# A change to a kernel

A Trainium2 kernel in Tile. Each change is traced through the code before it is run; then its result is given, and at the end why.

## The inputs

From the reference program:

~~~python
D_MODEL = 1024
BATCH = 1
SEQ = 512
DEPTH = 2
CTX_LEN = 256
GRID_W = 64
HEAD_DIM = 64
N_Q_HEADS = 8
N_KV_HEADS = 2
Q_PER_KV = N_Q_HEADS // N_KV_HEADS
ATTN_WIDTH = N_Q_HEADS * HEAD_DIM
KV_WIDTH = N_KV_HEADS * HEAD_DIM
WINDOW = 128
Q_BLOCK = 128
ROPE_BASE = 10000.0
ROPE_PAIRS_PER_AXIS = HEAD_DIM // 4
CONV_WIDTH = 256
CONV_K = 3
SSM_WIDTH = 256
SSM_GROUP = 16
SSM_GROUPS = SSM_WIDTH // SSM_GROUP
SSM_STATE = 64
MIX_WIDTH = ATTN_WIDTH + CONV_WIDTH + SSM_WIDTH
IN_WIDTH = ATTN_WIDTH + 2 * KV_WIDTH + 3 * CONV_WIDTH + SSM_WIDTH
D_FF = 4 * D_MODEL
N_MOD = 6
EPS = 1e-6
NEG_INF = -1e30
kernel_name = 'hybrid_dit_parallel_groups'
_drawn_inputs = setup_inputs
def setup_inputs(seed: int = 0) -> dict:
    key = jax.random.key(seed)
    ks = jax.random.split(key, 24)
    f32 = jnp.float32
    nrm = lambda k, shape, s: jax.random.normal(k, shape, f32) * s
    lam_im_base = jnp.pi * jnp.arange(SSM_STATE, dtype=f32)
    return {
        'x': nrm(ks[0], (BATCH, SEQ, D_MODEL), 1.0),
        'c': nrm(ks[1], (BATCH, D_MODEL), 1.0),
        'ctx': nrm(ks[2], (BATCH, CTX_LEN, D_MODEL), 1.0),
        'c_ctx': nrm(ks[3], (D_MODEL,), 1.0),
        'w_ada': nrm(ks[4], (DEPTH, D_MODEL, N_MOD * D_MODEL), 0.5 * D_MODEL ** -0.5),
        'b_ada': nrm(ks[5], (DEPTH, N_MOD * D_MODEL), 0.02),
        'norm_g': 1.0 + nrm(ks[6], (DEPTH, 4, D_MODEL), 0.02),
        'w_in': nrm(ks[7], (DEPTH, D_MODEL, IN_WIDTH), D_MODEL ** -0.5),
        'conv_w': nrm(ks[8], (DEPTH, CONV_K, CONV_WIDTH), CONV_K ** -0.5),
        'attn_sink': nrm(ks[9], (DEPTH, N_Q_HEADS), 0.5),
        'ssm_lam_re': -0.5 + nrm(ks[10], (DEPTH, 2, SSM_GROUPS, SSM_STATE), 0.01),
        'ssm_lam_im': lam_im_base + nrm(ks[11], (DEPTH, 2, SSM_GROUPS, SSM_STATE), 0.01),
        'ssm_log_dt': jax.random.uniform(ks[12], (DEPTH, 2, SSM_GROUPS), f32,
                                         minval=math.log(1e-3), maxval=math.log(1e-1)),
        'ssm_b_re': nrm(ks[13], (DEPTH, 2, SSM_GROUPS, SSM_STATE, SSM_GROUP), (2 * SSM_GROUP) ** -0.5),
        'ssm_b_im': nrm(ks[14], (DEPTH, 2, SSM_GROUPS, SSM_STATE, SSM_GROUP), (2 * SSM_GROUP) ** -0.5),
        'ssm_c_re': nrm(ks[15], (DEPTH, 2, SSM_GROUPS, SSM_GROUP, SSM_STATE), (2 * SSM_STATE) ** -0.5),
        'ssm_c_im': nrm(ks[16], (DEPTH, 2, SSM_GROUPS, SSM_GROUP, SSM_STATE), (2 * SSM_STATE) ** -0.5),
        'ssm_d': nrm(ks[17], (DEPTH, SSM_WIDTH), 1.0),
        'w_glu': nrm(ks[18], (DEPTH, SSM_WIDTH, SSM_WIDTH), SSM_WIDTH ** -0.5),
        'b_glu': nrm(ks[19], (DEPTH, SSM_WIDTH), 0.02),
        'w_out': nrm(ks[20], (DEPTH, MIX_WIDTH, D_MODEL), MIX_WIDTH ** -0.5),
        'w_mlp_in': nrm(ks[21], (DEPTH, D_MODEL, D_FF), D_MODEL ** -0.5),
        'w_mlp_out': nrm(ks[22], (DEPTH, D_FF, D_MODEL), D_FF ** -0.5),
    }
def setup_inputs(seed=0):
    import zlib
    import numpy as np
    out = dict(_drawn_inputs(seed))
    spreads = {}
    factors = {'norm_g': 2.816,
     'attn_sink': 64.0,
     'ssm_lam_re': 64.0,
     'ssm_lam_im': 34.744,
     'ssm_log_dt': 39.72,
     'ssm_b_re': 50.28,
     'ssm_b_im': 48.576,
     'ssm_c_re': 50.552,
     'ssm_c_im': 49.072,
     'b_glu': 64.0}
    for name, (base, spread) in spreads.items():
        noise = np.random.default_rng([zlib.crc32(name.encode()), seed]).standard_normal(out[name].shape)
        drawn = base * np.exp(spread * noise) if base else spread * noise
        out[name] = __import__('jax').numpy.asarray(drawn.astype(out[name].dtype))
    for name, factor in factors.items():
        out[name] = (out[name] * factor).astype(out[name].dtype)
    return out
~~~

## The kernel

This version passes the check below. Parts that the changes do not touch are left out, as marked.

~~~python
import numpy as np
from contextlib import ExitStack
import concourse.bass as bass
import concourse.tile as tile
from concourse import mybir
F32 = mybir.dt.float32
F32R = mybir.dt.float32r
BF16 = mybir.dt.bfloat16
I32 = mybir.dt.int32
AF = mybir.ActivationFunctionType
OP = mybir.AluOpType
AX = mybir.AxisListType
P = 128
D = 1024
NL = 512
NCX = 256
NT = NL + NCX
NEG = -1e30
MAGIC = 12582912.0
TS = 8
NCH = NT // TS
CCH = NCX // TS
LCH = NL // TS
def consts():
# ... lines 25 to 30 left out
    fr = (np.float32(10000.0) ** (-np.arange(16, dtype=np.float32) / np.float32(16))).astype(np.float32)
    ar, ac = row[:, None] * fr, col[:, None] * fr
    cos = np.concatenate([np.cos(ar), np.cos(ar), np.cos(ac), np.cos(ac)], 1)
    sin = np.concatenate([-np.sin(ar), np.sin(ar), -np.sin(ac), np.sin(ac)], 1)
    rope = np.stack([cos, sin], 1).astype(np.float32)
    rope = np.ascontiguousarray(rope.reshape(4, P, 2, 64).transpose(1, 0, 2, 3))
# ... lines 37 to 40 left out
    def pair(x):
        x = x.reshape(2, 2, 8, 2, *x.shape[3:])
        return np.moveaxis(x, (3, 4), (1, 2)).reshape(2, P, 2, 8, *x.shape[5:])
    def blocks(w, k):
        return w.reshape(2, -1, k, P, w.shape[2]).transpose(0, 1, 3, 2, 4).reshape(2, -1, P, k * w.shape[2])
    def cols(w):
        return w.reshape(2, 8, P, -1, P).transpose(0, 3, 2, 1, 4).reshape(2, -1, P, 1024)
    def ig(w, axis):
        s = w.shape
        return w.reshape(*s[:axis], 16, 16, *s[axis + 1:]).swapaxes(axis, axis + 1).reshape(s)
# ... lines 51 to 70 left out
def bc(ap, axis, n):
    return ap.unsqueeze(axis).to_broadcast(list(ap.shape[:axis]) + [n] + list(ap.shape[axis:]))
def ssm_params(E, a):
    nc, tc = E.nc, E.tc
    V = nc.vector
    cst = E.cst
    E.pw = cst.tile([P, 2, 32, 9], F32, name="ssm_pw")
    E.fz = cst.tile([P, 2, 32], F32, name="ssm_fz")
    E.w8 = cst.tile([P, 2, 32], F32, name="ssm_w8")
    E.r8 = cst.tile([P, 32], F32, name="ssm_r8")
    with tc.tile_pool(name="prm", bufs=1) as pool:
        cnt = [0]
        def new(dt=F32, shape=(P, 32)):
            cnt[0] += 1
            return pool.tile(list(shape), dt, name=f"prm{cnt[0]}")
        def tt(x, y, op, o=None):
            o = new() if o is None else o
            V.tensor_tensor(out=o, in0=x, in1=y, op=op)
            return o
        def ts(x, s1, op0, s2=None, op1=None, o=None):
            o = new() if o is None else o
            if s2 is None:
                V.tensor_scalar(out=o, in0=x, scalar1=s1, scalar2=None, op0=op0)
            else:
                V.tensor_scalar(out=o, in0=x, scalar1=s1, scalar2=s2, op0=op0, op1=op1)
            return o
        def stt(x, s, y, op0, op1, o=None):
            o = new() if o is None else o
            V.scalar_tensor_tensor(out=o, in0=x, scalar=s, in1=y, op0=op0, op1=op1)
            return o
        def mul(x, y, o=None):
            return tt(x, y, OP.mult, o)
        def add(x, y, o=None):
            return tt(x, y, OP.add, o)
        def sub(x, y, o=None):
            return tt(x, y, OP.subtract, o)
        def rnd(x, s):
            t = ts(x, s, OP.mult, MAGIC, OP.add)
            return ts(t, MAGIC, OP.subtract)
        def horner(r, cs):
            q = ts(r, cs[0], OP.mult)
            for c in cs[1:]:
                q = stt(q, c, r, OP.add, OP.mult)
            return q
        def pow2(kf):
            b = ts(kf, 127.0, OP.add)
            i = new(I32)
            V.tensor_copy(i, b)
            j = new(I32)
            V.tensor_scalar(out=j, in0=i, scalar1=23, scalar2=None, op0=OP.logical_shift_left)
            return j.bitcast(F32)
        def exp(x):
            x = ts(x, 126.0, OP.min, -126.0, OP.max)
            kf = rnd(x, 1.4426950408889634)
            r = stt(kf, -0.693359375, x, OP.mult, OP.add)
            r = stt(kf, 2.12194440e-4, r, OP.mult, OP.add)
            q = horner(r, [1 / 5040, 1 / 720, 1 / 120, 1 / 24, 1 / 6, 0.5, 1.0])
            p = ts(q, 1.0, OP.add)
            k1 = rnd(kf, 0.5)
            k2 = sub(kf, k1)
            return mul(mul(p, pow2(k1)), pow2(k2))
        def sincos(t):
            n = rnd(t, 0.6366197723675814)
            r = t
            rest = np.pi / 2
            for k in range(5):
                m = np.floor(np.log2(rest))
                part = np.floor(rest / 2.0 ** (m - 7)) * 2.0 ** (m - 7) if k < 4 else rest
                rest = rest - part
                r = stt(n, -float(part), r, OP.mult, OP.add)
            z = mul(r, r)
            q = ts(z, -1.9515295891e-4, OP.mult, 8.3321608736e-3, OP.add)
            q = mul(q, z)
            q = stt(q, -1.6666654611e-1, z, OP.add, OP.mult)
            s = stt(q, 1.0, r, OP.add, OP.mult)
            q = ts(z, 2.443315711809948e-5, OP.mult, -1.388731625493765e-3, OP.add)
            q = mul(q, z)
            q = stt(q, 4.166664568298827e-2, z, OP.add, OP.mult)
            q = stt(q, -0.5, z, OP.add, OP.mult)
            c = ts(q, 1.0, OP.add)
            ni = new(I32)
            V.tensor_copy(ni, n)
            n1 = ts(n, 1.0, OP.add)
            n1i = new(I32)
            V.tensor_copy(n1i, n1)
            def bit(v, m):
                b = new(I32)
                V.tensor_scalar(out=b, in0=v, scalar1=m, scalar2=None, op0=OP.bitwise_and)
                f = new()
                V.tensor_copy(f, b)
                return f
            odd = bit(ni, 1)
            even = ts(odd, -1.0, OP.mult, 1.0, OP.add)
            ss = ts(bit(ni, 2), -1.0, OP.mult, 1.0, OP.add)
            cs_ = ts(bit(n1i, 2), -1.0, OP.mult, 1.0, OP.add)
            so = mul(add(mul(s, even), mul(c, odd)), ss)
            co = mul(add(mul(c, even), mul(s, odd)), cs_)
            return so, co
        def cmul(ar, ai, br, bi, o_r, o_i, shape):
            t1, t2, t3, t4 = (new(shape=shape) for _ in range(4))
            mul(ar, br, t1)
            mul(ai, bi, t2)
            mul(ar, bi, t3)
            mul(ai, br, t4)
            sub(t1, t2, o_r)
            add(t3, t4, o_i)
        lp = new(shape=(P, 96))
        nc.sync.dma_start(lp, a["ssm_prm"])
        lr, li, ld = lp[:, 0:32], lp[:, 32:64], lp[:, 64:96]
        dt = exp(ld)
        r = exp(mul(lr, dt))
        sn, cs = sincos(mul(li, dt))
        pw = E.pw
        V.memset(pw[:, 0, :, 0], 1.0)
        V.memset(pw[:, 1, :, 0], 0.0)
        mul(r, cs, pw[:, 0, :, 1])
        mul(r, sn, pw[:, 1, :, 1])
        nre = ts(pw[:, 0, :, 1], 1.0, OP.subtract)
        mx = tt(ts(lr, -1.0, OP.mult), lr, OP.max)
        mi = tt(ts(li, -1.0, OP.mult), li, OP.max)
        mx = tt(mx, mi, OP.max)
        rn = new()
        V.reciprocal(rn, mx)
        ar, ai = mul(lr, rn), mul(li, rn)
        den = add(mul(ar, ar), mul(ai, ai))
        V.reciprocal(den, den)
        den = mul(den, rn)
        nai = ts(ai, -1.0, OP.mult)
        cr, ci = new(), new()
        cmul(nre, pw[:, 1, :, 1], ar, nai, cr, ci, (P, 32))
        mul(cr, den, E.fz[:, 0])
        mul(ci, den, E.fz[:, 1])
        done = 1
        for m in (1, 2, 4):
            def bcst(ap):
                return ap if m == 1 else bc(ap, 2, m)
            src = (lambda q: pw[:, q, :, 1:1 + m]) if m > 1 else (lambda q: pw[:, q, :, 1])
            dst = (lambda q: pw[:, q, :, m + 1:2 * m + 1]) if m > 1 else (lambda q: pw[:, q, :, 2])
            cmul(src(0), src(1), bcst(pw[:, 0, :, m]), bcst(pw[:, 1, :, m]), dst(0), dst(1),
                 (P, 32) if m == 1 else (P, 32, m))
        r2 = mul(r, r)
        r4 = mul(r2, r2)
        mul(r4, r4, E.r8)
        ur, ui = cs, sn
        for k in range(3):
            o_r, o_i = (E.w8[:, 0], E.w8[:, 1]) if k == 2 else (new(), new())
            cmul(ur, ui, ur, ui, o_r, o_i, (P, 32))
            ur, ui = o_r, o_i
def ssm_load(E, a, l):
    nc = E.nc
    S = Env()
    S.b = E.mp.tile([P, 2, 16, 16], F32, name="ssm_b", tag="T3", bufs=2)
    S.bb = E.mp.tile([P, 2, 16, 16], F32, name="ssm_bb", tag="ssm_bb", bufs=1)
    S.c = E.mp.tile([P, 2, 2, P], F32, name="ssm_c", tag="ssm_c", bufs=1)
    nc.sync.dma_start(S.b, a["ssm_b"][l])
    nc.sync.dma_start(S.c, a["ssm_c"][l])
    nc.vector.tensor_scalar(out=S.c[:, 1], in0=S.c[:, 1], scalar1=-1.0, scalar2=None, op0=OP.mult)
    lc = slice(l * 16, l * 16 + 16)
    fr, fi = bc(E.fz[:, 0, lc], 2, 16), bc(E.fz[:, 1, lc], 2, 16)
    t1 = E.mp.tile([P, 16, 16], F32, name="ssm_t", tag="tt", bufs=2)
    t2 = E.mp.tile([P, 16, 16], F32, name="ssm_t", tag="tt", bufs=2)
    V = nc.vector
    V.tensor_mul(t1, S.b[:, 0], fr)
    V.tensor_mul(t2, S.b[:, 1], fi)
    V.tensor_sub(S.bb[:, 0], t1, t2)
    t1 = E.mp.tile([P, 16, 16], F32, name="ssm_t", tag="tt", bufs=2)
    t2 = E.mp.tile([P, 16, 16], F32, name="ssm_t", tag="tt", bufs=2)
    V.tensor_mul(t1, S.b[:, 1], fr)
    V.tensor_mul(t2, S.b[:, 0], fi)
    V.tensor_add(S.bb[:, 1], t1, t2)
    S.dd = E.mp.tile([16, 16, 16], F32, name="ssm_dd", tag="ssm_dd", bufs=1)
    dv = a["ssm_d"][l].rearrange("(o g i) -> o g i", o=1, g=16)
    nc.sync.dma_start(S.dd, dv.to_broadcast([16, 16, 16]))
    V.tensor_mul(S.dd, S.dd, bc(E.ident[:16, :16], 1, 16))
    return S
def ssm_table(E, l, d, a0, na, tab):
    nc = E.nc
    V, G = nc.vector, nc.gpsimd
    c0 = (l * 2 + d) * 8 + a0
    cs = slice(c0, c0 + na)
    tb = tab if d == 0 else tab[:, :, :, ::-1]
    G.memset(tb[:, 0, :, 0:1], 1.0)
# ... lines 253 to 255 left out
    while m < NCH:
        n = min(m, NCH - m)
        wrb, wib = bc(wr, 2, n), bc(wi, 2, n)
        t1 = E.mp.tile([P, 8, 32], F32, name="ssm_tt", tag="tt", bufs=2)[:, :na, :n]
        t2 = E.mp.tile([P, 8, 32], F32, name="ssm_tt", tag="tt", bufs=2)[:, :na, :n]
        ar, ai = tb[:, 0, :, 0:n], tb[:, 1, :, 0:n]
        o_r, o_i = tb[:, 0, :, m:m + n], tb[:, 1, :, m:m + n]
        V.tensor_mul(o_r, ar, wrb)
        G.tensor_mul(t1, ai, wib)
        V.tensor_sub(o_r, o_r, t1)
        G.tensor_mul(o_i, ar, wib)
        G.tensor_mul(t2, ai, wrb)
        V.tensor_add(o_i, o_i, t2)
        m *= 2
        if m < NCH:
            nw = E.mp.tile([P, 4, 8], F32, name="ssm_w", tag="ssm_w", bufs=2)[:, :, :na]
# ... lines 272 to 276 left out
def ssm_mats(E, S, l, half):
    nc = E.nc
    V, G = nc.vector, nc.gpsimd
    U = {}
    cb = E.mp.tile([P, 2, 2, 4, 2, 16], F32, name="ssm_cb", tag="ssm_cb", bufs=1)
# ... lines 282 to 287 left out
    for d in range(2):
# ... lines 289 to 295 left out
        sl = slice(0, 8) if d == 0 else slice(7, None, -1)
        pr, pi = bc(E.pw[:, 0, cs, sl], 3, 16), bc(E.pw[:, 1, cs, sl], 3, 16)
        br, bi = bc(S.bb[:, 0, bs], 2, 8), bc(S.bb[:, 1, bs], 2, 8)
        def cm(o_r, o_i, xr, xi, yr, yi, neg):
            t = E.mp.tile([P, 4, 8, 16], F32, name="ssm_m", tag="T3", bufs=2)
            V.tensor_mul(o_r, xr, yr)
            G.tensor_mul(t, xi, yi)
            V.tensor_sub(o_r, o_r, t)
            t = E.mp.tile([P, 4, 8, 16], F32, name="ssm_m", tag="T3", bufs=2)
            G.tensor_mul(o_i, xr, yi)
            G.tensor_mul(t, xi, yr)
            V.tensor_add(o_i, o_i, t) if not neg else V.tensor_sub(o_i, t, o_i)
        cm(x[:, 0], x[:, 1], pr, pi, br, bi, False)
        u.x = x
        xt = E.mp.tile([P, 2, 4, P], F32, name="ssm_xt", tag="B4", bufs=E.nb4)
        for q in range(2):
            pt = E.pt(E.ps)
            for k in range(4):
                nc.tensor.transpose(pt[:, k * P:(k + 1) * P], x[:, q, k].rearrange("p m j -> p (m j)"), E.ident)
            E.copy(xt[:, q].rearrange("p k c -> p (k c)"), pt)
        u.xt = xt
    for d in range(2):
        pk = E.pt(E.ps)
        for k in range(4):
            ok = pk[:, k * 32:(k + 1) * 32]
# ... lines 321 to 332 left out
                                 skip_group_check=True)
                nc.tensor.matmul(pk[:16, k * 32:(k + 1) * 32], yy[:, 1, k, 7], ri, start=False, stop=True,
                                 skip_group_check=True)
        ks = E.mp.tile([P, 16, 8], F32, name="ssm_k", tag="ssm_k", bufs=2)
        E.copy(ks, pk[:, :P].rearrange("p (g i) -> p i g", i=16))
        st = E.strips[l]
        if d == 0:
            V.tensor_add(ks[:16], ks[:16], S.dd[:, half * 8:half * 8 + 8].rearrange("j g i -> j i g"))
            E.bdma(st[7:15, :, half].rearrange("m j c -> (m j) c"), ks.rearrange("p i g -> p (i g)"))
        else:
            E.bdma(st[0:7, :, half].rearrange("m j c -> (m j) c"), ks[:112].rearrange("p i g -> p (i g)"))
    return U
def ssm_tm(E, l, half):
    tm = E.mp.tile([P, P, 8], F32, name="ssm_tm", tag="ssm_tm", bufs=1)
    st = E.strips[l]
    E.bdma(tm.rearrange("p (t i) g -> p t (i g)", t=8),
           bass.AP(tensor=st.tensor, offset=st.offset + half * P, ap=[[256, P], [4096, 8], [1, P]]))
    return tm
def ssm_spill(E):
    nc = E.nc
    E.sp_t = E.tc.dram_tile([2, P, 2, 8, NCH], F32, name="sp_t")
    E.sp_x = E.tc.dram_tile([2, 2, P, 1024], F32, name="sp_x")
    E.sp_o = E.tc.dram_tile([2, 2, P, 1024], F32, name="sp_o")
    S = ssm_load(E, E.a, 1)
    yield
    for half in range(2):
        U = ssm_mats(E, S, 1, half)
# ... lines 360 to 366 left out
        for d in range(2):
            a0 = half * 4
            tab = E.mp.tile([P, 2, 4, NCH], F32, name="ssm_tab", tag="B4", bufs=E.nb4)
# ... lines 370 to 372 left out
def ssm_fill(E, half):
    U = {}
    for d in range(2):
        u = U[d] = Env()
        c0 = (2 + d) * 8 + half * 4
        u.cs = slice(c0, c0 + 4)
        u.xt = E.mp.tile([P, 2, 4, P], F32, name="ssm_xt", tag="B4", bufs=E.nb4)
        E.bdma(u.xt.rearrange("p q k c -> p (q k c)"), E.sp_x[half, d])
    for d in range(2):
        U[d].o = E.mp.tile([P, 2, 4, 8, 16], F32, name="ssm_o", tag="B4", bufs=E.nb4)
        E.bdma(U[d].o.rearrange("p q k t i -> p (q k t i)"), E.sp_o[half, d])
    return U
def ssm_out_mat(E, S, u, half, d):
    nc = E.nc
    V, G = nc.vector, nc.gpsimd
    cs = u.cs
    sl = slice(1, 9) if d == 0 else slice(8, 0, -1)
    pr, pi = bc(E.pw[:, 0, cs, sl], 3, 16), bc(E.pw[:, 1, cs, sl], 3, 16)
    pn = slice(half * 64, half * 64 + 64)
    cr = bc(S.c[:, 0, d, pn].rearrange("p (a i) -> p a i", i=16), 2, 8)
    ci = bc(S.c[:, 1, d, pn].rearrange("p (a i) -> p a i", i=16), 2, 8)
    o = E.mp.tile([P, 2, 4, 8, 16], F32, name="ssm_o", tag="B4", bufs=E.nb4)
    t1 = E.mp.tile([P, 4, 8, 16], F32, name="ssm_m", tag="T3", bufs=2)
    t2 = E.mp.tile([P, 4, 8, 16], F32, name="ssm_m", tag="T3", bufs=2)
    V.tensor_mul(o[:, 0], pr, cr)
    G.tensor_mul(t1, pi, ci)
    V.tensor_add(o[:, 0], o[:, 0], t1)
    G.tensor_mul(o[:, 1], pr, ci)
    G.tensor_mul(t2, pi, cr)
    V.tensor_sub(o[:, 1], o[:, 1], t2)
    u.o = o
def ssm_scan(E, S, U, u_t, l, half, lat_only):
    nc = E.nc
    V, G = nc.vector, nc.gpsimd
    sp = {}
    for d in range(2):
        u = U[d]
        c0 = 0 if d == 0 else CCH
        pd = [E.pt(E.ps) for _ in range(2)]
        for q in range(2):
            for k in range(4):
# ... lines 414 to 418 left out
        z = E.mp.tile([P, 2, 4, NCH], F32, name="ssm_z", tag="ssm_z", bufs=2)
        t = E.mp.tile([P, 2, 4, NCH], F32, name="ssm_zt", tag="T3", bufs=2)
# ... lines 421 to 427 left out
        zo = E.mp.tile([P, 2, 4, NCH], F32, name="ssm_zo", tag="ssm_z", bufs=2)
# ... lines 429 to 435 left out
        s = E.mp.tile([P, 2, 4, NCH + CCH], F32, name="ssm_s", tag="A4", bufs=E.na4)
        t = E.mp.tile([P, 2, 4, NCH], F32, name="ssm_zt", tag="T3", bufs=2)
# ... lines 438 to 456 left out
def ssm_read(E, U, tm, sp, u_t, half, y_d, lat_only):
    nc = E.nc
    V = nc.vector
    lo = CCH if lat_only else 0
    n = NCH - lo
    pys = [E.pt(E.ps) for _ in range(2)]
    for k in range(4):
        def out(g):
            return pys[g][:, k * n:(k + 1) * n]
        for g in range(2):
            g8 = 2 * k + g
            nc.tensor.matmul(out(g), tm[:, :, g8], u_t[:, half * 8 + g8, lo:NCH], start=True, stop=False,
                             skip_group_check=True)
        for d in range(2):
            for q in range(2):
                for g in range(2):
                    rows = slice(g * 64, g * 64 + 64)
                    nc.tensor.matmul(out(g), U[d].o[rows, q, k].rearrange("p t i -> p (t i)"),
                                     sp[d][rows, q, k, lo:NCH], start=False, stop=d == 1 and q == 1,
                                     skip_group_check=True)
    for b, py in enumerate(pys):
        py = py[:, :4 * n].rearrange("p (g c) -> p g c", g=4)
        y2 = E.mp.tile([P, 4, NCH], F32, name="ssm_y2", tag="ssm_y", bufs=2)[:, :, :n]
        gl = E.mp.tile([P, 4, NCH], F32, name="ssm_gl", tag="ssm_y", bufs=2)[:, :, :n]
        nc.scalar.activation(y2, py, AF.Square)
        V.tensor_scalar(out=y2, in0=y2, scalar1=0.044715, scalar2=1.0, op0=OP.mult, op1=OP.add)
        V.tensor_mul(y2, y2, py)
        nc.scalar.activation(y2, y2, AF.Tanh, scale=0.7978845608028654)
        V.scalar_tensor_tensor(out=gl, in0=y2, scalar=1.0, in1=py, op0=OP.add, op1=OP.mult)
        g0 = half * 8 + b
        E.bdma(y_d[:, :, g0:g0 + 7:2, lo:NCH].rearrange("t i g c -> (t i) g c"), gl)
def ssm_glu(E, pool, a, l, y_d, lat_only, put):
    nc = E.nc
    V = nc.vector
# ... lines 491 to 495 left out
    for th in range(2):
        tsl = slice(th * 4, th * 4 + 4)
        yc = []
        for k in range(2):
            y = pool.tile([P, 4, NCH], F32, name="glu_y", tag="p3", bufs=E.np3)[:, :, :n]
            E.bdma(y, y_d[tsl, k * 8:(k + 1) * 8, :, lo:NCH].rearrange("t i g c -> (i g) t c"))
            yc.append(y)
        for m in range(2):
# ... lines 504 to 507 left out
            sg = pool.tile([P, 4, NCH], F32, name="glu_s", tag="p3", bufs=E.np3)[:, :, :n]
# ... lines 509 to 511 left out
def setup(E, tc, a):
    E.tc, E.nc = tc, tc.nc
    E.copy = lambda o, i: E.nc.scalar.copy(o, i)
    E.bdma = lambda o, i: E.nc.sync.dma_start(o, i)
    E.pt = lambda tag: E.pp.tile([P, 1024 if tag == 'q' else 512], F32, name="ps_" + tag, tag=E.pb[tag][1],
                                 bufs=E.pb[tag][0])
    E.f4 = lambda shape, dt=F32: E.f4p.tile(shape, dt, name="f4", tag="f4", bufs=E.nf4)
    E.t2 = lambda shape, dt=F32: E.sm.tile(shape, dt, name="t2", tag="t2", bufs=4)
    E.g4 = lambda shape, dt=F32: E.g4p.tile(shape, dt, name="g4", tag="g4", bufs=E.ng4)
    E.p3 = lambda shape, dt=F32: E.ap.tile(shape, dt, name="p3", tag="p3", bufs=E.np3)
def rsqrt_mean(E, ss, tag="rs"):
    V = E.nc.vector
    n = ss.shape[1]
    b = E.sm.tile([P, 4, 6 if n > 2 else 2], F32, name=tag, tag=tag if n < 3 else "rs6", bufs=4 if n < 3 else 1)
    v, z, t, r = (b[:, k, :n] for k in range(4))
    def ts(o, x, s1, op0, s2, op1):
        V.tensor_scalar(out=o, in0=x, scalar1=s1, scalar2=s2, op0=op0, op1=op1)
    ts(v, ss, 1.0 / D, OP.mult, 1e-6, OP.add)
    V.tensor_scalar(out=t.bitcast(I32), in0=v.bitcast(I32), scalar1=1, scalar2=None, op0=OP.logical_shift_right)
    ts(z.bitcast(I32), t.bitcast(I32), -1.0, OP.mult, float(0x5F1FFFF9), OP.add)
    k = 0.703952253
    def zvz():
        if n == 1:
            ts(t, z, v, OP.mult, z, OP.mult)
        else:
            V.tensor_mul(t, z, z)
            V.tensor_mul(t, t, v)
    zvz()
    V.scalar_tensor_tensor(out=z, in0=t, scalar=2.38924456, in1=z, op0=OP.subtract, op1=OP.mult)
    zvz()
    ts(r, t, -0.375 * k ** 5, OP.mult, 1.25 * k ** 3, OP.add)
    V.tensor_mul(r, r, t)
    V.scalar_tensor_tensor(out=r, in0=r, scalar=1.875 * k, in1=z, op0=OP.subtract, op1=OP.mult)
    return r
def wtile(E, shape, dt=F32):
    return E.wp.tile(shape, dt, name="w", tag="w", bufs=E.nw)
def wload(E, views):
    nc = E.nc
    raws, out = [], []
    for v in views:
        raws.append(wtile(E, [P, 1024]))
        nc.sync.dma_start(raws[-1], v)
    for turn, raw in enumerate(raws):
        hi, lo = (wtile(E, [P, 1024], F32R) for _ in range(2))
        nc.scalar.copy(hi, raw)
        (nc.gpsimd if turn % 2 else nc.vector).tensor_sub(lo, raw, hi.bitcast(F32))
        out.append((hi, lo))
    return out
def blocks(E, w, b0, n, k):
    return [[x.rearrange("p (k c) -> p k c", k=k) for x in hl] for hl in wload(E, [w[b0 + i] for i in range(n)])]
def w_out_load(E, l, half):
    return [x for b in (0, 2) for x in blocks(E, E.a["w_out"][l, half], b, 2, 2)]
def mm3(nc, out, lh, ll, rh, rl, first, last):
    nc.tensor.matmul(out, lh, rh, start=first, stop=False)
    nc.tensor.matmul(out, lh, rl, start=False, stop=False)
    nc.tensor.matmul(out, ll, rh, start=False, stop=last)
def sq_sum(E, x, acc, dump=None):
    if dump is None:
        dump = E.sm.tile([P, 512], BF16, name="dump", tag="dump", bufs=2)[:, :x.shape[1]]
    E.nc.scalar.activation(dump, x, AF.Square, accum_out=acc)
def new_ss(E):
    return E.sm.tile([P, 2, 2], F32, name="ss", tag="ss", bufs=6)
def residual(E, hs, fs, r, dst, first=None):
    nc = E.nc
    ss = E.sm.tile([P, 2], F32, name="ss2", tag="ss2", bufs=4)
    for k, (h, f) in enumerate(zip(hs, fs)):
        for x, cs in ([(f, slice(0, D))] if first is None else [(first[k], slice(0, 512)), (f[:, 512:], slice(512, D))]):
            nc.vector.scalar_tensor_tensor(out=h[:, cs], in0=x, scalar=r[:, k:k + 1], in1=h[:, cs], op0=OP.mult,
                                           op1=OP.add)
        nc.sync.dma_start(dst[k], h)
        sq_sum(E, h, ss[:, k:k + 1], f)
    r = rsqrt_mean(E, ss, "rs2")
    for k, (h, f) in enumerate(zip(hs, fs)):
        nc.scalar.mul(f, h, r[:, k:k + 1])
class Cols:
    def __init__(self, E, alloc, n):
        per = 1024 // n
        self.per, self.n = per, n
        self.t = [[alloc([P, per, n], F32R) for _ in range(8 // per)] for _ in range(2)]
    def __call__(self, q, kc, ts=slice(None)):
        return self.t[q][kc // self.per][:, kc % self.per, ts]
def transpose_mod(E, xn, w, A, sh, dst, ts=slice(None), tag='m', mode=((), (1, 3, 5, 7)), ks=range(8)):
    nc = E.nc
    n = len(xn) * P
    for k in ks:
        pt = E.pt(tag)
        for i, x in enumerate(xn):
            nc.tensor.transpose(pt[:, i * P:(i + 1) * P], x[:, k * P:(k + 1) * P], E.ident)
        a_, s_ = A[:, w, k:k + 1], sh[:, w, k:k + 1]
        hi, lo = dst(0, k, ts), dst(1, k, ts)
        nc.scalar.activation(hi, pt[:, :n], AF.Identity, bias=s_, scale=a_)
        full = E.t2([P, 512])[:, :n]
        if k in mode[0]:
            nc.scalar.activation(full, pt[:, :n], AF.Identity, bias=s_, scale=a_)
        else:
            nc.vector.tensor_scalar(out=full, in0=pt[:, :n], scalar1=a_, scalar2=s_, op0=OP.mult, op1=OP.add)
        (nc.gpsimd if k in mode[1] else nc.vector).tensor_sub(lo, full, hi.bitcast(F32))
def ada_init(E, a):
    nc = E.nc
    E.cT = E.cst.tile([P, 8, 32], F32, name="cT")
    E.vecs = E.cst.tile([P, 64], F32, name="vecs")
    E.bglu = E.cst.tile([P, 4], F32, name="bglu")
    nc.sync.dma_start(E.vecs, a["vecs"])
    t = E.sm.tile([P, 16], F32, name="c_t")
# ... lines 616 to 621 left out
def ada_layer(E, a, l):
    M = Env()
    M.mod = [E.cst.tile([P, 2, 16], F32, name=f"mod{l}{s}") for s in range(3)]
    M.A = [E.cst.tile([P, 2, 8], F32, name=f"A{l}{s}") for s in range(2)]
    M.gpre = E.vecs[:, 16 + 16 * l:32 + 16 * l].rearrange("p (n k) -> p n k", n=2)
    M.gd = E.tc.dram_tile([2, 2, D], F32, name=f"gd{l}")
    return M
def ada_slice(E, a, M, l, s):
    nc = E.nc
    V = nc.vector
# ... lines 632 to 657 left out
        V.scalar_tensor_tensor(out=M.A[k], in0=M.mod[s][:, :, o:o + 8], scalar=1.0, in1=bc(M.gpre[:, k], 1, 2),
                               op0=OP.add, op1=OP.mult)
# ... lines 660 to 669 left out
def ada_half(E, a, M, l, h, rows):
    nc = E.nc
    V = nc.vector
# ... lines 673 to 688 left out
    ks = slice(h * 4, h * 4 + 4)
    V.scalar_tensor_tensor(out=M.A[0][:, :, ks], in0=mv[:, :, 1], scalar=1.0, in1=bc(M.gpre[:, 0, ks], 1, 2),
                           op0=OP.add, op1=OP.mult)
def load_gate(E, M, k, w):
    g = E.f4([P, D])
    E.nc.sync.dma_start(g, M.gd[k, w:w + 1].to_broadcast([P, D]))
    return g
def attn_q(E, kv, q):
# ... lines 697 to 701 left out
    qs = E.ap.tile([P, 2, 2, P], F32R, name="qs", tag="qs", bufs=E.nqs)
    pv = pt[:, :256].rearrange("p (i t) -> p i t", i=2)
    for e in range(2):
        a_, b_ = slice(64 * e, 64 * e + 64), slice(64 - 64 * e, 128 - 64 * e)
        nc.scalar.copy(qs[a_, :, e], pv[a_])
        nc.vector.tensor_sub(qs[b_, :, e], pv[a_], qs[a_, :, e].bitcast(F32))
    return qs
def attn_scores(E, blk, kv, qs, lat, kt):
    nc = E.nc
    V = nc.vector
# ... lines 712 to 716 left out
    st = E.sm.tile([P, 4, 4], F32, name="st", tag="st", bufs=4)
    mx, nm, sm, es = (st[:, k] for k in range(4))
    for i in range(4):
        pq = E.pt('q')
# ... lines 721 to 728 left out
        V.tensor_tensor_reduce(out=p[i][:, :nk * P], in0=pq[:, l0:768],
                               in1=E.mask[:, moff:moff + nk].rearrange("p a b -> p (a b)"), scale=0.125,
                               scalar=-3e38, op0=OP.add, op1=OP.max, accum_out=mx[:, i:i + 1])
    h4 = slice(kv * 4, kv * 4 + 4)
    V.scalar_tensor_tensor(out=nm, in0=mx, scalar=-1.0, in1=E.nsink[:, h4], op0=OP.mult, op1=OP.min)
    V.tensor_sub(es, nm, E.nsink[:, h4])
    nc.scalar.activation(es, es, AF.Exp)
# ... lines 736 to 738 left out
    V.tensor_add(sm, sm, es)
    V.reciprocal(sm, sm)
    for i in range(4):
        V.tensor_scalar(out=p[i][:, :nk * P], in0=p[i][:, :nk * P], scalar1=sm[:, i:i + 1], scalar2=None,
                        op0=OP.mult)
    return p, keys
def attn_values(E, kv, p, keys, v, mix):
    nc = E.nc
    V = nc.vector
    nk = len(keys)
    pts = E.ap.tile([P, 5, 512], F32, name="pts", tag="pts", bufs=1)
# ... lines 750 to 764 left out
def rope(E, out, src, t, nh):
    nc = E.nc
    V = nc.vector
    C, S = E.rope[:, t, 0], E.rope[:, t, 1]
# ... lines 769 to 775 left out
    for f in range(2):
        V.tensor_mul(t4[:, :, :, f], s4[:, :, :, 1 - f], bc(S4[:, :, f], 1, nh))
    nc.gpsimd.tensor_add(out, out, tmp[:, :nh * 64])
def hybrid_kernel(tc, a, out):
    E = Env()
    setup(E, tc, a)
    nc = E.nc
    V, G = nc.vector, nc.gpsimd
    E.nw, E.nf4, E.ng4, E.np3 = 10, 19, 12, 8
    E.smode = (), (1, 2, 5, 6)
    E.nqs, E.ps = 3, 's'
    E.vlag, E.vfirst, E.plag = 1, True, 3
    E.nada, E.ada1 = 1, {4: 2, 5: 2, 6: 2, 7: 2}
    E.npr = {1: 3, 2: 2, 3: 2}
    with ExitStack() as ctx:
        E.cst = ctx.enter_context(tc.tile_pool(name="cst", bufs=1))
        E.sm = ctx.enter_context(tc.tile_pool(name="sm", bufs=1))
        E.wp = ctx.enter_context(tc.tile_pool(name="wp", bufs=1))
        E.f4p = ctx.enter_context(tc.tile_pool(name="f4p", bufs=1))
        E.ident = E.cst.tile([P, P], F32, name="ident")
        nc.sync.dma_start(E.ident, a["k_ident"])
        E.strips = [tc.dram_tile([15, 16, 2, P], F32, name=f"strips{l}") for l in range(2)]
        E.a, E.out = a, out
        E.h_in = [a["x"][0, t * P:(t + 1) * P] for t in range(4)] + [a["ctx"][0, t * P:(t + 1) * P] for t in range(2)]
        hd = tc.dram_tile([3, 6, P, D], F32, name="h_d")
        E.h_d = [[E.h_in[t] for t in range(6)]] + [[hd[k, t] for t in range(6)] for k in range(3)]
        E.Ms = [None, None]
# ... lines 803 to 807 left out
def psum_phase(E, name, **bufs):
    E.pb = {tag: (n, f"{i}{tag}") for i, (tag, n) in enumerate(bufs.items())}
    return E.tc.tile_pool(name="ps" + name, bufs=1, space=bass.MemoryType.PSUM, reuse_waits="tile")
def block(E, l, cols):
    tc, nc, a = E.tc, E.nc, E.a
    with psum_phase(E, f"w{l}", s=3, a=1, m=4) as E.pp, \
            tc.tile_pool(name=f"ssm{l}", bufs=1, reuse_waits="tile") as E.mp:
        E.ps, E.na4, E.nb4 = 's', 2 + 2 * l, 3 + l
        E.xa = lambda shape: E.mp.tile(shape, F32, name="ssm_x", tag="A4", bufs=E.na4)
        if l == 0:
            cols = startup(E)
        st = phase_w(E, l, cols)
    with psum_phase(E, f"a{l}", m=2, t=2, q=2) as E.pp, \
            tc.tile_pool(name=f"att{l}", bufs=1, reuse_waits="tile") as E.ap:
        phase_a(E, l, cols, st)
    with psum_phase(E, f"m{l}", m=3, a=1, q=2) as E.pp, \
            tc.tile_pool(name=f"mlp{l}", bufs=1, reuse_waits="tile") as E.g4p, \
            tc.tile_pool(name=f"prep{l}", bufs=1, reuse_waits="tile") as E.mp:
        E.ps, E.nb4 = 'a', 2
        E.xa = E.f4
        a2 = phase_post(E, l, st)
        return phase_mlp(E, l, a2)
def drain(gen):
    for _ in gen:
        pass
def startup(E):
    nc, a = E.nc, E.a
    V, G = nc.vector, nc.gpsimd
    E.S = ssm_load(E, a, 0)
    xs = {}
    for t in (4, 5, 0, 1, 2, 3):
        xs[t] = E.f4([P, D])
        nc.sync.dma_start(xs[t], E.h_in[t])
    E.Ms = [ada_layer(E, a, l) for l in range(2)]
    M = E.Ms[0]
    ss = E.sm.tile([P, 2, 6], F32, name="ss6", tag="ss6", bufs=1)
    for t in (4, 5, 0, 1, 2, 3):
        for k in range(2):
            sq_sum(E, xs[t][:, k * 512:(k + 1) * 512], ss[:, k, t:t + 1])
    V.tensor_add(ss[:, 0], ss[:, 0], ss[:, 1])
    r = rsqrt_mean(E, ss[:, 0])
    for t in (4, 5, 0, 1, 2, 3):
        V.tensor_scalar(out=xs[t], in0=xs[t], scalar1=r[:, t:t + 1], scalar2=None, op0=OP.mult)
    cols = [None, None]
    rows = E.f4([P, 2, 512])[:64]
    V.memset(rows, 0.0)
    for b in range(2):
        bv = a["b_ada"][0, b * D:(b + 1) * D].rearrange("(o h c) -> o h c", o=1, h=2)
        nc.sync.dma_start(rows[32 * b:32 * b + 2], bv.to_broadcast([2, 2, 512]))
    for h in range(2):
        ada_half(E, a, M, 0, h, rows)
        if h:
            next(E.up)
        if h == 0:
            E.wu = blocks(E, a["w_u"][0], 0, 2, 8)
            E.up = u_proj(E, 0, cols, 'm', (1, 0))
        for w in (1, 0):
            if h == 0:
                cols[w] = Cols(E, E.f4, NCX if w else NL)
            transpose_mod(E, [xs[t] for t in ((4, 5) if w else range(4))], w, M.A[0], M.mod[0][:, :, 0:8], cols[w], tag='s',
                          mode=E.smode, ks=range(h * 4, h * 4 + 4))
    drain(E.up)
    E.U0 = ssm_mats(E, E.S, 0, 0), ssm_tm(E, 0, 0)
    return cols
def cols_proj(E, pt, w, m, A, ks=range(8)):
    wh, wl = w[m]
    for kc in ks:
        mm3(E.nc, pt, wh[:, kc], wl[:, kc], A(0, kc), A(1, kc), kc == 0, kc == 7)
def u_proj(E, l, cols, tag, order):
    nc = E.nc
    E.u_d = E.tc.dram_tile([8, 16, 16, P], F32, name=f"u_d{l}")
# ... lines 879 to 888 left out
    for h in range(2):
        for sg in order:
            for m in range(2):
# ... lines 892 to 898 left out
                else:
                    nc.scalar.copy(us[m][:, :, :CCH], v)
                    nc.vector.tensor_copy(us[m][:, :, NCH:], v)
        yield
    for m in range(2):
        E.bdma(E.u_d[:, m * 8:(m + 1) * 8].rearrange("t i g c -> (i g) t c"), us[m])
def phase_w(E, l, cols):
    nc, a, tc = E.nc, E.a, E.tc
    V, G = nc.vector, nc.gpsimd
# ... lines 908 to 912 left out
    def ada_steps():
        for s in range(E.nada if l else 1, 3):
            yield from ada_slice(E, a, E.Ms[l], l, s)
    ada = ada_steps()
    def step(n):
        for _ in range(n):
            next(ada, None)
    def proj_T(m, w, sg):
        n, A = segs[sg]
        pt = E.pt('m')[:, :n]
        cols_proj(E, pt, w, m, A)
        return pt
    cw = E.vecs[:, 48 + 6 * l:54 + 6 * l].rearrange("p (j m) -> p j m", j=3)
    u_t = E.mp.tile([P, 16, P], F32, name="u_t")
    S = E.S if l == 0 else Env()
    S.tab = [E.mp.tile([P, 2, 8, NCH], F32, name=f"ssm_tab{d}") for d in range(2)]
# ... lines 929 to 937 left out
    def conv(part, w):
        for m in range(2):
            if part == "cc":
                zs[m] = E.f4([P, 516 + NCX])
                G.memset(zs[m], 0.0)
            for sg in range(nsg):
                n = segs[sg][0]
                o = 514 if sg else 0
                pt = proj_T(m, w, sg)
                z = zs[m]
                if part == "cc":
                    nc.scalar.copy(z[:, o + 1:o + n + 1], pt)
                elif part == "cx":
                    V.tensor_mul(z[:, o + 1:o + n + 1], z[:, o + 1:o + n + 1], pt)
                    if sg == 0:
                        zs["y", m] = E.f4([P, NT])
                    y = zs["y", m][:, (NL if sg else 0):][:, :n]
                    V.tensor_scalar(out=y, in0=z[:, o:o + n], scalar1=cw[:, 0, m:m + 1], scalar2=None, op0=OP.mult)
                    for j in (1, 2):
                        V.scalar_tensor_tensor(out=y, in0=z[:, o + j:o + j + n], scalar=cw[:, j, m:m + 1], in1=y,
                                               op0=OP.mult, op1=OP.add)
                else:
                    if sg == 0:
                        mC[m] = [E.f4([P, NT], F32R) for _ in range(2)]
                    cs = slice(NL if sg else 0, (NL if sg else 0) + n)
                    y = zs["y", m][:, cs]
                    V.tensor_mul(y, y, pt)
                    nc.scalar.copy(mC[m][0][:, cs], y)
                    G.tensor_sub(mC[m][1][:, cs], y, mC[m][0][:, cs].bitcast(F32))
# ... lines 967 to 975 left out
    if both:
        ssm_read(E, U0, t0, s0, u_t, 0, y_d, not both)
        conv("cc", wcc)
        U1 = ssm_mats(E, S, 0, 1)
    else:
        conv("cc", wcc)
        U1 = ssm_fill(E, 1)
        s1 = ssm_scan(E, S, U1, u_t, l, 1, not both)
        ssm_read(E, U0, t0, s0, u_t, 0, y_d, not both)
    t1 = ssm_tm(E, l, 1)
    wcb = blocks(E, wc, 0, 2, 8)
    step(5)
    conv("cx", wcx)
    if both:
        s1 = ssm_scan(E, S, U1, u_t, l, 1, not both)
    ssm_read(E, U1, t1, s1, u_t, 1, y_d, not both)
    step(6)
    conv("cb", wcb)
# ... lines 994 to 996 left out
def phase_a(E, l, cols, st):
    nc, a = E.nc, E.a
    V, G = nc.vector, nc.gpsimd
# ... lines 1000 to 1002 left out
    E.mask = E.ap.tile([P, 9, P], F32, name="mask")
    E.rope = E.ap.tile([P, 4, 2, 64], F32, name="ropet")
    nc.sync.dma_start(E.mask, a["k_mask"])
    nc.sync.dma_start(E.rope, a["k_rope"])
    E.nsink = E.sm.tile([P, 8], F32, name="nsink", tag="nsink", bufs=1)
    sv = a["attn_sink"][l].rearrange("(o c) -> o c", o=1)
    nc.sync.dma_start(E.nsink, sv.to_broadcast([P, 8]))
    V.tensor_scalar(out=E.nsink, in0=E.nsink, scalar1=-1.0, scalar2=None, op0=OP.mult)
    wkv = blocks(E, a["w_kv"][l], 0, 2, 4)
    kt = [E.ap.tile([P, 2, NT], F32R, name=f"kt{q}") for q in range(2)]
    vt = E.ap.tile([P, 6, P], F32, name="vt")
    def rows_proj(t, ws, n):
        A, j = (aL, t) if t < 4 else (aC, t - 4)
        pt = E.pt('m')[:, :n]
        kc = 0
        for wh, wl in ws:
            for k in range(wh.shape[1]):
                js = slice(j * P, (j + 1) * P)
                mm3(nc, pt, A(0, kc, js), A(1, kc, js), wh[:, k], wl[:, k], kc == 0, kc == 7)
                kc += 1
        return pt
    for grp in ((4, 5), (0, 1, 2, 3)):
        ks = []
        for t in grp:
            pt = rows_proj(t, wkv, 256)
# ... lines 1028 to 1033 left out
            else:
                V.tensor_copy(k, bc(pt[:, :P].rearrange("p (h x) -> p h x", h=2), 2, 2))
            ks.append(k)
        for kv in range(2):
            pt = E.pt('t')
            n = len(grp) * P
            for i, k in enumerate(ks):
                nc.tensor.transpose(pt[:, i * P:(i + 1) * P], k[:, kv].rearrange("p e x -> p (e x)"), E.ident)
            ts = slice(0, NL) if len(grp) == 4 else slice(NL, NT)
# ... lines 1043 to 1048 left out
    def q_proj(t):
        q_all[t] = E.ap.tile([P, 512], F32, name="q", tag="q", bufs=4)
        pt = rows_proj(t, wq, 512)
        if t < 4:
            rope(E, q_all[t], pt, t, 8)
        else:
            nc.scalar.copy(q_all[t], pt)
# ... lines 1056 to 1058 left out
    def put(m, th, sg, y, lo):
        f = E.p3([P, 4, NCH])[:, :, :sg.shape[2]]
        V.tensor_mul(f, sg, y)
        for c0, c1, cs in (((CCH, NCH, slice(0, NL)), (0, CCH, slice(NL, NT))) if both else ((0, LCH, slice(0, NL)),)):
            hv, lv = (mS[m][q][:, cs].rearrange("p (c t) -> p t c", t=8)[:, th * 4:th * 4 + 4] for q in range(2))
            nc.scalar.copy(hv, f[:, :, c0:c1])
            G.tensor_sub(lv, f[:, :, c0:c1], hv.bitcast(F32))
# ... lines 1066 to 1069 left out
    def mix_cols(q, kc, t):
        if kc < 4:
            return mAl[q][kc // 2][:, kc % 2, t * P:(t + 1) * P] if t < 4 else mAc[q][:, kc, (t - 4) * P:(t - 3) * P]
        return (st.mC if kc < 6 else mS)[kc % 2][q][:, t * P:(t + 1) * P]
    def out_proj(t, w):
        pt = E.pt('m')
        for kc in range(8):
            wh, wl = w[kc // 2]
            mm3(nc, pt, mix_cols(0, kc, t), mix_cols(1, kc, t), wh[:, kc % 2], wl[:, kc % 2], kc == 0, kc == 7)
        return pt
# ... lines 1080 to 1095 left out
    for t in order[:4]:
        q_proj(t)
    done = 0
    units = [(i, t, kv) for i, t in enumerate(order) for kv in range(2)]
    qss, pend = [], []
    def values():
        (i0, t0, kv0), pk0 = pend.pop(0)
        ts = slice((t0 % 4) * P, (t0 % 4 + 1) * P)
        def mix(q):
            return mAl[q][kv0][:, :, ts] if t0 < 4 else mAc[q][:, kv0 * 2:kv0 * 2 + 2, ts]
        attn_values(E, kv0, *pk0, vt, mix)
        return kv0 == 0 and i0 >= E.plag
# ... lines 1108 to 1123 left out
def phase_post(E, l, st):
    nc, a = E.nc, E.a
    V, G = nc.vector, nc.gpsimd
    both = l == 0
    M = E.Ms[l]
# ... lines 1129 to 1146 left out
    def finish(pair, w, hs, fs, sp):
        V.tensor_add(sp[:, 0], sp[:, 0], sp[:, 1])
        r = rsqrt_mean(E, sp[:, 0])
        residual(E, hs, fs, r, [E.h_d[2 * l + 1][t] for t in pair], [st.m0[t] for t in pair])
    def columns(pair, w, hs, fs, sp):
        ts = slice(0, NCX) if w else slice(pair[0] * P, (pair[0] + 2) * P)
        transpose_mod(E, fs, w, M.A[1], sh, aC if w else aL, ts, 'q')
    aC = Cols(E, E.g4, NCX) if both else None
    aL = Cols(E, E.f4 if both else E.g4, NL)
    ps = [project(0)]
# ... lines 1157 to 1165 left out
def phase_mlp(E, l, cols):
    nc, a = E.nc, E.a
    V, G = nc.vector, nc.gpsimd
    both = l == 0
    M = E.Ms[l]
# ... lines 1171 to 1175 left out
    def ada_steps():
        if l == 0:
            for k in range(E.nada):
                yield from ada_slice(E, a, E.Ms[1], 1, k)
# ... lines 1180 to 1183 left out
        ts = part if part else slice(0, n)
# ... lines 1185 to 1191 left out
        V.scalar_tensor_tensor(out=s, in0=pt, scalar=0.0, in1=r, op0=OP.max, op1=OP.mult)
# ... lines 1193 to 1195 left out
    def h1_tiles():
        h1 = {}
        tl = [[E.f4([P, 2, NL], F32R) for _ in range(2)] for _ in range(2)]
        h1[0] = [lambda c, q=q: tl[q][c // 2][:, c % 2] for q in range(2)]
        if both:
            tcx = [E.f4([P, 4, NCX], F32R) for _ in range(2)]
            h1[1] = [lambda c, q=q: tcx[q][:, c] for q in range(2)]
        return h1
# ... lines 1204 to 1207 left out
        def get1(k):
            w.extend(blocks(E, w1, g * 4 + k * 2, 2, 8))
            for _ in range(E.ada1.get(g, 0)):
                next(ada, None)
        def get2(k):
            ws.extend(blocks(E, w2, g * 4 + k * 2, 2, 1))
# ... lines 1214 to 1290 left out
def kernel(**inputs):
    import concourse.bacc as bacc
    from concourse.bass_utils import run_bass_kernel_spmd
    nc = bacc.Bacc("TRN2", target_bir_lowering=False, num_devices=1)
    arrays = {f"in_{n}": v for n, v in {**layout(inputs), **consts()}.items()}
    args = {n[3:]: nc.dram_tensor(n, v.shape, mybir.dt.from_np(v.dtype), kind="ExternalInput").ap()
            for n, v in arrays.items()}
    out = nc.dram_tensor("out_0_dram", (1, NL, D), F32, kind="ExternalOutput").ap()
    with tile.TileContext(nc, schedule_with_timeline_sim=True) as tc:
        hybrid_kernel(tc, args, out)
    r = run_bass_kernel_spmd(nc, [arrays], core_ids=[0])
    return r.results[0]["out_0_dram"]
~~~

## The check

Each version is built for the chip and then run in the instruction-level simulator with its race detector on. The run must end, and the outputs must be finite and agree with the reference within bounds. A version can fail by a data race, a semaphore race, a deadlock, NaN or inf, wrong values, a read of memory that it has not written, or a refusal by the build. The simulator fills memory that was never written with NaN and refuses most reads of bytes that still belong to an earlier tile. Tile gives a tile its slot at its first write; tiles of one tag take their slots in the order in which the code first writes them, while other ready work may be reordered; a deadlock over slots is found when the kernel is built. The race detector takes semaphore waits and drains, with what follows from them, as order. Queue order serves between TensorE's matmuls and transposes, except in the row-tile case below; on another engine it does not order a compute instruction's write after an earlier compute instruction's read, whatever the distance. It also counts as data races, when nothing orders them, two engines on one PSUM bank and 32-partition quadrant, reads included; two matmuls from different row tiles of one tiling mode into one bank and quadrant; and two Pool instructions in which different Q7 cores both read or both write the same 16 partitions, the cores being counted from each operand's start partition. A wait on an engine's compute instruction covers its earlier compute instructions. Most reads of SBUF or PSUM bytes last written under another tensor's name are refused, padding included.

## Change 1, to the kernel above

~~~diff
--- before.py
+++ after.py
@@ -812,7 +812,7 @@
     tc, nc, a = E.tc, E.nc, E.a
     with psum_phase(E, f"w{l}", s=3, a=1, m=4) as E.pp, \
             tc.tile_pool(name=f"ssm{l}", bufs=1, reuse_waits="tile") as E.mp:
-        E.ps, E.na4, E.nb4 = 's', 2 + 2 * l, 3 + l
+        E.ps, E.na4, E.nb4 = 's', 3 + (4 - 3) * l, 3 + (4 - 3) * l
         E.xa = lambda shape: E.mp.tile(shape, F32, name="ssm_x", tag="A4", bufs=E.na4)
         if l == 0:
             cols = startup(E)
@@ -833,7 +833,6 @@
 def startup(E):
     nc, a = E.nc, E.a
     V, G = nc.vector, nc.gpsimd
-    E.S = ssm_load(E, a, 0)
     xs = {}
     for t in (4, 5, 0, 1, 2, 3):
         xs[t] = E.f4([P, D])
@@ -867,7 +866,9 @@
             transpose_mod(E, [xs[t] for t in ((4, 5) if w else range(4))], w, M.A[0], M.mod[0][:, :, 0:8], cols[w], tag='s',
                           mode=E.smode, ks=range(h * 4, h * 4 + 4))
     drain(E.up)
+    E.S = ssm_load(E, a, 0)
     E.U0 = ssm_mats(E, E.S, 0, 0), ssm_tm(E, 0, 0)
+    E.U1 = ssm_mats(E, E.S, 0, 1)
     return cols
 def cols_proj(E, pt, w, m, A, ks=range(8)):
     wh, wl = w[m]
@@ -976,7 +977,7 @@
     if both:
         ssm_read(E, U0, t0, s0, u_t, 0, y_d, not both)
         conv("cc", wcc)
-        U1 = ssm_mats(E, S, 0, 1)
+        U1 = E.U1
     else:
         conv("cc", wcc)
         U1 = ssm_fill(E, 1)
~~~

### Trace

1. Hunks in order.
 - `block`: `na4` at l=0 goes from 2 to 3. At l=1 it stays 4. `nb4` stays 3 and 4. Tag "A4".
 - `startup`, top: `E.S = ssm_load(E, a, 0)` is removed. Tags T3, tt, ssm_bb, ssm_c, ssm_dd.
 - `startup`, end: `ssm_load` is placed after `drain(E.up)`, and `E.U1 = ssm_mats(E, E.S, 0, 1)` is added after the half-0 call. Tags ssm_cb, A4, T3, B4, ssm_k, PSUM tag 's'.
 - `phase_w`: `U1 = E.U1` replaces the late `ssm_mats` call.

2. A4 growth. The widest printed A4 tile is `ssm_s`, `[P, 2, 4, NCH + CCH]`: 2*4*128*4 = 4096 bytes. One more slot adds 4 KiB per partition at l=0 only. The total includes tiles on left-out lines, so it cannot be formed. No space finding follows.

3. Moved `ssm_load`. Does anything read `E.S` before its new place? The printed part of `startup` reads it first in `ssm_mats(E, E.S, 0, 0)`, directly after the load. `phase_w` reads it later through `S = E.S if l == 0`. `E.fz` comes from `ssm_params` and `E.ident` from the kernel head; neither depends on the move. `ada_half` and `u_proj` are partly left out, but no printed line of theirs names S. This closes at the line `E.S = ssm_load(E, a, 0)` above its readers.

4. Strips and `ssm_tm`. Does writing half 1 earlier disturb half 0? The writes go to `st[7:15, :, half]` and `st[0:7, :, half]`; `ssm_tm` reads at `offset=st.offset + half * P`. The halves are disjoint in the third index. `E.U1` holds only U, and `t1 = ssm_tm(E, l, 1)` still runs later. Closed by the `half` index.

5. B4 slots at l=0: three. First writes by code order now run:
 - U0.xt[0] takes slot 0 and U0.xt[1] takes slot 1.
 - U1.xt[0] takes slot 2.
 - U1.xt[1] finds no free slot and must wait for U0.xt[0].
U0's xt must live until half 0's scan in `phase_w`: its left-out lines 414 to 418 fill the `pd` tiles, and `ssm_fill` restores exactly `u.xt` and `u.o` for scan and read. Previously U1's xt came after `ssm_read(E, U0, ...)`, when all of half 0 was finished.

6. Can half 0's scan run while U1.xt[1] waits? Its two transposed tiles `pt = E.pt(E.ps)` (q=0, 1) hold two of the three 's' slots until `E.copy(xt[:, q]...)`. The pk tiles then pass through the third. The scan asks for `pd = [E.pt(E.ps) for _ in range(2)]`, two tiles with one slot left. Whether pd[0] can be emptied alone depends on left-out lines 421 to 427. This first squeeze is not certain by itself.

7. Suppose it resolves. U1.xt[1] then takes slot 0, and U0.xt[1] is freed after scan d=1. `ssm_read(E, U0, ...)` needs `U[d].o[rows, q, k]` for both d, so half 0 needs two B4 tiles from `ssm_out_mat`. Its call site is left out, but the tag is printed: `name="ssm_o", tag="B4"`. U0.o[0] takes slot 1. U0.o[1] needs one of:
 - slot 2, U1.xt[0], which lives until `s1 = ssm_scan(E, S, U1, ...)`;
 - slot 0, U1.xt[1], the same;
 - slot 1, U0.o[0], which lives until half 0's read, a read that sums d=0 and d=1 and needs U0.o[1].
If the call precedes the scan, there are even more live B4 tiles.

8. Could half 1's scan be brought forward to free U1.xt[0]? Half 0's `pys = [E.pt(E.ps) for _ in range(2)]` precede it in tag 's'. They start from `tm` without o, then hold two slots until the missing U0.o[1] supplies their last matmuls. One slot remains for two pd tiles. Emptying pd[0] needs the scan's `ssm_zt` tile, tag T3, two slots. The T3 tiles t1 and t2 of U0.o[1] come earlier in that tag: `G.tensor_mul(t1, pi, ci)` does not need o, while their readers `V.tensor_add(o[:, 0], o[:, 0], t1)` and `V.tensor_sub(o[:, 1], o[:, 1], t2)` do. Both T3 slots are therefore held, and U1's scan cannot get ahead. The circle closes: U0.o[1] waits for U1.xt, U1.xt for half 1's scan, and that scan for slots held by work waiting on U0.o[1].

9. The extra A4 slot helps x and s tiles only; it leaves B4, at three, unrelieved. ssm_cb with one buffer and ssm_k with two are consumed inside each `ssm_mats` on the printed uses, so they add no second circle.

10. Weighing: the moved load and the strips hold. The lifetime of U1's two xt tiles now spans half 0's scan, out matrices and read, with `nb4` = 3 where four live tiles are needed. The forecast is a slot deadlock found when the kernel is built. The unformed space total is the lesser risk, and the left-out scan lines leave a small remainder.

Verdict before the run: it deadlocks (chance of passing: 6 in 100).

### Result

The version deadlocked.

~~~text
DeadlockException: Deadlock detected!
Tile nsink_9920 (needed by I-9921, InstDMACopy from kernel.py::1010) is waiting for a slot of tag 'nsink' (without tag= or offset=, a tile's tag is its name) of pool 'sm' (bufs=1); all of that tag's slots are held by nsink_2074.
Tile ssm_s_1806 (needed by I-1808, InstMemset from kernel.py::444) is waiting for a slot of tag 'A4' of pool 'ssm0' (bufs=3); all of that tag's slots are held by ssm_s_1285, ssm_s_1338, ssm_s_1753.
Tile ssm_tm_1523 (needed by I-1524, InstDMACopy from kernel.py::515) is waiting for a slot of tag 'ssm_tm' (without tag= or offset=, a tile's tag is its name) of pool 'ssm0' (bufs=1); all of that tag's slots are held by ssm_tm_911.
Tile ssm_o_1348 (needed by I-1351, InstTensorTensor from kernel.py::397) is waiting for a slot of tag 'B4' of pool 'ssm0' (bufs=3); all of that tag's slots are held by ssm_o_1294, ssm_xt_928, ssm_xt_950.
Tile ps_s_1719 (needed by I-1728, InstMatmult from kernel.py::415) is waiting for a slot of tag '0s' of pool 'psw0' (bufs=3); all of that tag's slots are held by ps_s_1357, ps_s_1358, ps_s_1718.
Tile ssm_zt_1737 (needed by I-1741, InstTensorTensor from kernel.py::425) is waiting for a slot of tag 'T3' of pool 'ssm0' (bufs=2); all of that tag's slots are held by ssm_m_1349, ssm_m_1350.
Tile w_2324 (needed by I-2326, InstTensorCopy from kernel.py::556) is waiting for a slot of tag 'w' (without tag= or offset=, a tile's tag is its name) of pool 'wp' (bufs=10); all of that tag's slots are held by w_2081, w_2082, w_2085, w_2086, w_2312, w_2313, w_2316, w_2317, w_2320, w_2322.
If the tiles on a line above must be live at the same time, raise bufs= for their tag or give some of them another tag.
  line 1300, in kernel: with tile.TileContext(nc, schedule_with_timeline_sim=True) as tc:
~~~

## Trying a fix

Steps 5 to 8 found it: `ssm_o_1348`, half 0's second output matrix, lacks a B4 slot beside `ssm_o_1294` and half 1's `ssm_xt_928` and `ssm_xt_950`; `ps_s_1357`, `ps_s_1358`, `ssm_m_1349` and `ssm_m_1350` hold what half 1's scan needs. Four B4 slots are needed; the change's added slot went to A4.

~~~diff
--- before.py
+++ after.py
@@ -813,5 +813,5 @@
     with psum_phase(E, f"w{l}", s=3, a=1, m=4) as E.pp, \
             tc.tile_pool(name=f"ssm{l}", bufs=1, reuse_waits="tile") as E.mp:
-        E.ps, E.na4, E.nb4 = 's', 3 + (4 - 3) * l, 3 + (4 - 3) * l
+        E.ps, E.na4, E.nb4 = 's', 2 + 2 * l, 4
         E.xa = lambda shape: E.mp.tile(shape, F32, name="ssm_x", tag="A4", bufs=E.na4)
         if l == 0:
~~~

With four B4 slots both xt pairs fit, and `ssm_o_1294` and `ssm_o_1348` take the slots that half 0's scan frees, so its read can end. The slot comes from A4, whose printed tiles are also 4096 bytes wide, so the pool should not grow. Two A4 slots served before; the x tiles are likely done inside `ssm_mats`, before the scan's s tiles. The left-out lines are the main risk: another circle there, or a late reader of x. Chance of passing: 86 in 100.

The patched version passed the check.

The patched version passed, so four B4 slots suffice at l=0 and two A4 slots still serve. That is a cure; it was not run on a chip. It gives up the third A4 slot that the change added at l=0, a part of the change that no run shows to be needed. The moved load and the early half-1 `ssm_mats` stay. That the x tiles are done inside `ssm_mats` rested partly on left-out lines, as the try said.

## Why change 1 failed

The rule that decides the case comes from the message: tiles of one tag that are live together need as many `bufs`. Before the change, `U1 = ssm_mats(E, S, 0, 1)` came after `ssm_read(E, U0, ...)`, the last reader of half 0's o tiles. Half 1's xt tiles therefore followed them in B4, and three slots served.

On a chip. The build stops while the instructions are being ordered, so no program exists and nothing reaches a chip.

The trace in hindsight. Steps 5, 7 and 8 decided it, and they hold.

Step 6 left the squeeze open; the result settles that half 0's scan got through it, since U0's two xt tiles, which die in that scan, no longer hold B4 slots. Step 7 left the call site of `ssm_out_mat` open; the numbers put `ssm_o_1294` between `ssm_s_1285` and `ssm_s_1338`, so likely within half 0's scan, once per direction. Step 8's claim that pd[0] needs the `ssm_zt` tile rested on left-out lines and is supported by the message's T3 line. Space was not the first failure, and the patched version fitted.

To carry over. When a producer of tiles is moved earlier under a shared tag, list that tag's tiles in their new first-write order and count those that must be live together against `bufs`. Then check whether the readers that would free them need slots, in other tags, held by work waiting on the missing tile.
